# A change to a kernel

A Trainium2 kernel in raw Bass. Each change is traced through the code before it is run; then its result is given, and at the end why.

## The inputs

From the reference program:

~~~python
D_MODEL = 1024
BATCH = 1
SEQ = 256
DEPTH = 1
ATTN_HEADS = 8
ATTN_HEAD_DIM = 64
ATTN_WIDTH = ATTN_HEADS * ATTN_HEAD_DIM
MOBA_BLOCK = 256
MOBA_TOP_K = 3
Q_BLOCK = 128
MLSTM_HEADS = 4
MLSTM_HEAD_DIM = 128
MLSTM_WIDTH = MLSTM_HEADS * MLSTM_HEAD_DIM
MLSTM_CHUNK = 128
CONV_WIDTH = 4
FFN_HIDDEN = -(-8 * D_MODEL // (3 * 256)) * 256
NORM_EPS = 1e-6
IN_SPLITS = (ATTN_WIDTH, ATTN_WIDTH, ATTN_WIDTH,
             MLSTM_WIDTH, MLSTM_WIDTH, MLSTM_WIDTH, MLSTM_WIDTH,
             MLSTM_HEADS, MLSTM_HEADS, D_MODEL, D_MODEL)
IN_WIDTH = sum(IN_SPLITS)
kernel_name = 'hybrid_moba_mlstm_swiglu'
_drawn_inputs = setup_inputs
def setup_inputs(seed: int = 0) -> dict:
    key = jax.random.key(seed)
    ks = jax.random.split(key, 16)
    f32 = jnp.float32
    nrm = lambda k, shp: jax.random.normal(k, shp, f32)
    return {
        'x': nrm(ks[0], (BATCH, SEQ, D_MODEL)),
        'mix_norm_g': 1.0 + 0.02 * nrm(ks[1], (DEPTH, D_MODEL)),
        'w_in': nrm(ks[2], (DEPTH, D_MODEL, IN_WIDTH)) * D_MODEL ** -0.5,
        'conv_qk': nrm(ks[3], (DEPTH, CONV_WIDTH, 2 * MLSTM_WIDTH)) * CONV_WIDTH ** -0.5,
        'b_igate': 0.1 * nrm(ks[4], (DEPTH, MLSTM_HEADS)),
        'b_fgate': jnp.linspace(3.0, 6.0, MLSTM_HEADS, dtype=f32)[None, :] + 0.1 * nrm(ks[5], (DEPTH, MLSTM_HEADS)),
        'mlstm_norm_g': 1.0 + 0.02 * nrm(ks[6], (DEPTH, MLSTM_WIDTH)),
        'w_out_attn': nrm(ks[7], (DEPTH, ATTN_WIDTH, D_MODEL)) * ATTN_WIDTH ** -0.5,
        'w_out_mlstm': nrm(ks[8], (DEPTH, MLSTM_WIDTH, D_MODEL)) * MLSTM_WIDTH ** -0.5,
        'w_o': nrm(ks[9], (DEPTH, D_MODEL, D_MODEL)) * D_MODEL ** -0.5,
        'ffn_norm_g': 1.0 + 0.02 * nrm(ks[10], (DEPTH, D_MODEL)),
        'w_ffn_gate': nrm(ks[11], (DEPTH, D_MODEL, FFN_HIDDEN)) * D_MODEL ** -0.5,
        'w_ffn_up': nrm(ks[12], (DEPTH, D_MODEL, FFN_HIDDEN)) * D_MODEL ** -0.5,
        'w_ffn_down': nrm(ks[13], (DEPTH, FFN_HIDDEN, D_MODEL)) * FFN_HIDDEN ** -0.5,
        'final_norm_g': 1.0 + 0.02 * nrm(ks[14], (D_MODEL,)),
    }
def setup_inputs(seed=0):
    import zlib
    import numpy as np
    out = dict(_drawn_inputs(seed))
    spreads = {}
    factors = {'mix_norm_g': 2.738,
     'b_igate': 64.0,
     'mlstm_norm_g': 5.43,
     'ffn_norm_g': 4.402,
     'final_norm_g': 8.265}
    for name, (base, spread) in spreads.items():
        noise = np.random.default_rng([zlib.crc32(name.encode()), seed]).standard_normal(out[name].shape)
        drawn = base * np.exp(spread * noise) if base else spread * noise
        out[name] = jnp.asarray(drawn.astype(out[name].dtype))
    for name, factor in factors.items():
        out[name] = (out[name] * factor).astype(out[name].dtype)
    return out
~~~

## The kernel

This version passes the check below. Parts that the changes do not touch are left out, as marked.

~~~python
from contextlib import ExitStack
import concourse.bass as bass
from concourse import mybir
ALU = mybir.AluOpType
ACT = mybir.ActivationFunctionType
F32 = mybir.dt.float32
F32R = mybir.dt.float32r
BF16 = mybir.dt.bfloat16
P = 128
S = 256
T = S // P
D = 1024
KT = D // P
H_A, D_A = 8, 64
H_M, D_M = 4, 128
W_A, W_M = H_A * D_A, H_M * D_M
CONV = 4
F = 2816
EPS = 1e-6
MASKED = -1e30
LOWEST = -3.0e38
Q_A, K_A, V_A = 0, W_A, 2 * W_A
Q_M = 3 * W_A
K_M, V_M, O_M = Q_M + W_M, Q_M + 2 * W_M, Q_M + 3 * W_M
I_M = Q_M + 4 * W_M
G_A = I_M + 2 * H_M
G_M = G_A + D
CH = 2048
RAW = 3
RING = 6
BLOCKS = [Q_M, K_M, Q_A, K_A, V_A, V_M, O_M, G_A, G_A + 512, G_M, G_M + 512]
FEATURE_MAJOR = 4
GATES = 7
NB = len(BLOCKS)
C_OUT = 2 * NB
C_WO = C_OUT + 4
C_FFN = C_WO + 4
FG = F // 256
FIRST = 0
QUARTERS = tuple(slice(D // 4 * n, D // 4 * (n + 1)) for n in range(4))
HALVES = (slice(0, D // 2), slice(D // 2, D))
WARM = 23
AHEAD = 4
def slot_of(c):
    return c % RING
def build(nc, x, mix_norm_g, w_in, conv_qk, b_igate, b_fgate, mlstm_norm_g, w_out_attn,
# ... lines 47 to 56 left out
    with ExitStack() as ctx:
        def sb(name, shape, dt=F32):
            return ctx.enter_context(nc.sbuf_tensor(name, shape, dt))
        def sem(name):
            return ctx.enter_context(nc.semaphore(name))
# ... lines 62 to 67 left out
        yT_lo = sb("yT_lo", [P, 8, S], F32R)
# ... lines 69 to 77 left out
        ident = sb("ident", [P, P])
# ... lines 79 to 85 left out
        rcol = sb("rcol", [P, 16])
# ... lines 87 to 113 left out
        wif = yT_hi[:, :, :].rearrange("p f n -> p (f n)")[:, 0:KT * 100].rearrange("p (k n) -> p k n", k=KT)
        row_i, row_f, row_l, row_b = (o_sb[0:H_M, n * S:(n + 1) * S] for n in range(4))
        row_m, row_e = (v_ml[0:H_M, n * S:(n + 1) * S] for n in range(2))
        row_one = w_ml[0:H_M, 0:S]
        wif_pad = w_ml[:, 512:512 + KT * 36].rearrange("p (k n) -> p k n", k=KT)
        wif_raw = w_ml[:, 1024:1024 + KT * 8].rearrange("p (k n) -> p k n", k=KT)
        dist = w_ml[:, 1100:1100 + 384]
        sel = pT[0:36, :, :].rearrange("p e n -> p (e n)")[:, 0:512]
        sel_r = yT_lo[0:36, 0:2, :].rearrange("p f n -> p (f n)")
        m_rows = yT_lo[0:36, 2, :]
        pp = ctx.enter_context(nc.psum_tensor("pp", [P, 4, 512], F32))
        pa = ctx.enter_context(nc.psum_tensor("pa", [P, 4, 512], F32))
        xT = [pa[:, k % 4, k // 4 * S:(k // 4 + 1) * S] for k in range(KT)]
        def score_bank(p, e):
            return pa[:, 2 * (1 - p % 2) + e, :]
        def pT_of(p):
            return (region_a[:, 0:768].rearrange("p (e n) -> p e n", e=2) if p == 1 else pT)
        NUM_BANK = (3, 0, 1, 3)
        def conv_in(ft):
            return pp[:, ft, 0:S] if ft < 4 else k_in[:, ft - 4, :]
# ... lines 134 to 150 left out
        chunk_used = sem("chunk_used")
        ones_set = sem("ones_set")
        pool_step = sem("pool_step")
        ident_set = sem("ident_set")
        wif_zeroed = sem("wif_zeroed")
        sel_set = sem("sel_set")
        sel_r_set = sem("sel_r_set")
        mrow_hi_set = sem("mrow_hi_set")
        mrow_lo_set = sem("mrow_lo_set")
        alibi_set = sem("alibi_set")
        sumsq_done = sem("sumsq_done")
        rstd_done = sem("rstd_done")
        normed = sem("normed")
        squares_warm = sem("squares_warm")
        first_half_loaded = sem("first_half_loaded")
        row_hi = [sem(f"row_hi{k}") for k in range(3)]
        meansq_set = sem("meansq_set")
        quarter_normed = sem("quarter_normed")
        first_half_lo = sem("first_half_lo")
# ... lines 170 to 178 left out
        proj_free = [sem(f"proj_free{s}") for s in range(2)]
# ... lines 180 to 190 left out
        exp_m_done = sem("exp_m_done")
        cols_turned = sem("cols_turned")
        m_spread = sem("m_spread")
        rcol_set = sem("rcol_set")
# ... lines 195 to 197 left out
        w_ready = sem("w_ready")
# ... lines 199 to 254 left out
        def as_source(ap, src):
            return ap.rearrange("p (k n) -> p k n", n=src.shape[-1])
        @block.sync
        def _(sp):
            def load(c, src):
                if c >= RAW:
                    sp.wait_ge(lo_ready, c - RAW + 1)
                if c == RAW:
                    sp.wait_ge(first_half_lo, 1)
                if c == 0:
                    sp.dma_start(as_source(w_raw[:, 0, 0:CH // 2], src), src[:, 0:2]).then_inc(first_half_loaded, 16)
                    sp.dma_start(as_source(w_raw[:, 0, CH // 2:CH], src), src[:, 2:4]).then_inc(chunk_loaded[0], 16)
                else:
                    sp.dma_start(as_source(w_raw[:, c % RAW, :], src), src).then_inc(chunk_loaded[c % RAW], 16)
# ... lines 269 to 307 left out
            def link(ins):
                steps[0] += 1
                ins.then_inc(pool_step, 1)
                pool.wait_ge(pool_step, steps[0])
            def rsqrt(n):
                pool.wait_ge(sumsq_done, 2 * n - 3)
                link(nc.gpsimd.tensor_scalar(meansq[:, n:n + 1], sumsq[:, 2 * n:2 * n + 1], EPS, None, ALU.add))
                pool.wait_ge(sumsq_done, 2 * n - 2)
                link(nc.gpsimd.tensor_tensor(meansq[:, n:n + 1], meansq[:, n:n + 1],
                                             sumsq[:, 2 * n + 1:2 * n + 2], ALU.add))
                nc.gpsimd.tensor_tensor(rstd[:, n:n + 1], meansq[:, n:n + 1], minus_half[:, 0:1],
                                        ALU.pow).then_inc(rstd_done, 1)
# ... lines 320 to 363 left out
            def out_gain(t, h):
                pool.wait_ge(x3_done[2 * t + h], 1)
                nc.gpsimd.tensor_tensor(rb_t[:, t, HALVES[h]], x_t[:, t, HALVES[h]], gain_fin[:, HALVES[h]], ALU.mult
                                        ).then_inc(gained[2 * t + h], 1)
            def out_rsqrt(t):
                pool.wait_ge(x3_meansq_set[t], 1)
                nc.gpsimd.tensor_tensor(rstd[:, 4 + t:5 + t], meansq[:, 4 + t:5 + t], minus_half[:, 0:1],
                                        ALU.pow).then_inc(rstd_done, 1)
# ... lines 372 to 376 left out
        def _(act):
            def split_hi(c):
                act.wait_ge(chunk_loaded[c % RAW], 16 * (c // RAW + 1))
                if c >= RING:
                    act.wait_ge(chunk_used, c - RING + 1)
                nc.scalar.activation(w_hi[:, slot_of(c), :], w_raw[:, c % RAW, :], ACT.Copy).then_inc(hi_ready, 1)
            def square(n, h, wait, value):
                act.wait_ge(wait, value)
                if n > 2 or h:
                    act.wait_ge(sumsq_done, 2 * n + h - 4)
                half = slice(512 * h, 512 * (h + 1))
                nc.scalar.activation(o_sb[:, half], x_t[:, n % 2, half], ACT.Square, scale=D ** -0.5,
                                     accum_out=sumsq[:, 2 * n + h:2 * n + h + 1]).then_inc(sumsq_done, 1)
            def turn_hi(e, t, banks):
                for b in range(2):
                    act.wait_ge(turned, 2 * e + b + 1)
                    nc.scalar.activation(hT_hi[:, 4 * b:4 * b + 4, t * P:(t + 1) * P],
                                         banks[b].rearrange("p (k n) -> p k n", k=4), ACT.Copy).then_inc(hT_hi_set, 1)
            def tap3(n):
                if n < 2:
                    act.wait_ge(chunk_used, 2)
                else:
                    act.wait_ge(k_in_set, n - 1)
                if n == 0:
                    act.wait_ge(vcol_set, 1)
                for ft in (2 * n, 2 * n + 1):
                    col = 4 + 3 * 8 + ft
                    ins = nc.scalar.activation(qk_m[:, ft, :], conv_in(ft), ACT.Copy, scale=vcol[:, col:col + 1])
                ins.then_inc(tap3_done, 1)
            def copy_k_in(h):
                act.wait_ge(chunk_used, 3 + h)
                nc.scalar.activation(k_in[:, 2 * h:2 * h + 2, :], pa[:, 2 * h:2 * h + 2, S:2 * S], ACT.Copy
                                     ).then_inc(k_in_rest, 1)
            def copy_rest(c):
                b, h = divmod(c, 2)
                act.wait_ge(chunk_used, c + 1)
                ft = 4 * (b - 2) + 2 * h
                nc.scalar.activation(qk_a[:, ft:ft + 2, :], pp[:, 2 * h:2 * h + 2, S:2 * S], ACT.Copy
                                     ).then_inc(qk_rest, 1)
            def read_block(b, dst, func):
                for t in range(T):
                    if t == 0:
                        act.wait_ge(tile0_done, b - FEATURE_MAJOR + 1)
                    else:
                        act.wait_ge(chunk_used, 2 * b + 2)
                    nc.scalar.activation(dst(t), pp[:, 2 * (b % 2) + t, :], func).then_inc(proj_free[b % 2], 1)
            def read_gate(b):
                n = b - GATES
                read_block(b, lambda t: (ra_t, rb_t)[n // 2][:, t, 512 * (n % 2):512 * (n % 2 + 1)], ACT.Sigmoid)
            def softmax_exp(p):
                act.wait_ge(nsmax_set, p + 1)
                for e in range(2):
                    for lo, hi, q in ((0, 128, 0), (128, 384, 1)):
                        n = 4 * p + 2 * e + q
                        part = prob[:, p % 2, e, lo:hi]
                        ins = nc.scalar.activation(part, part, ACT.Exp, bias=nsmax[:, n:n + 1],
                                                   scale=D_A ** -0.5, accum_out=ssum[:, n:n + 1])
                ins.then_inc(exp_done, 1)
            def copy_pT(p):
                act.wait_ge(prob_turned, p + 1)
                if p == 0:
                    act.wait_ge(m_spread, 1)
                elif p == 1:
                    act.wait_ge(qk_m_done, H_M)
                else:
                    act.wait_ge(pv_done, (1, 3)[p - 2])
                for e in range(2):
                    ins = nc.scalar.activation(pT_of(p)[:, e, :], score_bank(p, e)[:, 0:384], ACT.Copy)
                ins.then_inc(pT_set, 1)
            def ya_hi(p):
                act.wait_ge(pv_done, p + 1)
                nc.scalar.activation(yT_hi[:, p, :], pa[:, 2, p % 2 * S:(p % 2 + 1) * S], ACT.Copy).then_inc(ya_hi_set, 1)
            def ya_hi_first():
                act.wait_ge(pv_done, 2)
                nc.scalar.activation(yT_hi[:, 0:2, :], pa[:, 0, :].rearrange("p (f n) -> p f n", f=2), ACT.Copy
                                     ).then_inc(ya_hi_set, 2)
            def norm_half1(t):
                act.wait_ge(rstd_done, t + 1)
                nc.scalar.activation(rb_t[:, t, HALVES[1]], x_t[:, t, HALVES[1]], ACT.Copy, scale=rstd[:, t:t + 1]
                                     ).then_inc(half1_normed, 1)
            def xT_hi(k):
                act.wait_ge(turned, k + 1)
                nc.scalar.activation(hT_hi[:, k, :], xT[k], ACT.Copy, scale=gcol[:, k:k + 1]).then_inc(hT_hi_set, 1)
            act.dma_start(gain_rows, mix_norm_g.rearrange("a (k p) -> (a k) p", p=P)).then_inc(gain_loaded, 16)
            act.wait_ge(squares_warm, 1)
# ... lines 462 to 473 left out
            act.wait_ge(first_half_loaded, 16)
            nc.scalar.activation(w_hi[:, 0, 512:1024], w_raw[:, 0, 512:1024], ACT.Copy).then_inc(row_hi[1], 1)
            for k in range(1, 4):
                xT_hi(k)
# ... lines 478 to 482 left out
            for c in range(2, AHEAD):
                split_hi(c)
                if c == 2:
                    act.wait_ge(wif_padded, 2)
                    nc.scalar.activation(wif[:, :, 0:36], wif_pad, ACT.Copy).then_inc(wif_hi_set, 1)
                    nc.scalar.activation(wif[:, :, 36:64], wif_pad[:, :, 4:32], ACT.Copy).then_inc(wif_hi_set, 1)
            for c in range(C_OUT):
                if c == 1:
                    act.wait_ge(sel_set, 1)
                    nc.scalar.activation(sel_r, sel, ACT.Copy).then_inc(sel_r_set, 1)
                    nc.scalar.activation(m_rows, sel[:, 0:S], ACT.Copy, scale=0.0).then_inc(sel_r_set, 1)
                if c == 3:
                    act.wait_ge(scans_done, 1)
                    nc.scalar.activation(m_rows[0:H_M, :], row_m, ACT.Copy).then_inc(mrow_hi_set, 1)
                    nc.scalar.activation(row_e, row_e, ACT.Exp, scale=-1.0).then_inc(exp_m_done, 1)
                    tap3(2)
                if c in (4, 5):
                    for n in ((0, 1, 2), (3,))[c - 4]:
                        act.wait_ge(conv_step, 6 * (n + 1))
                        nc.scalar.activation(qk_m[:, 2 * n:2 * n + 2, :], qk_m[:, 2 * n:2 * n + 2, :],
                                             ACT.Silu).then_inc(silu_done, 1)
                if c == 5:
                    act.wait_ge(m_spread, 1)
                    act.wait_ge(rcol_set, 1)
                    act.wait_ge(alibi_set, 2)
                    for h in range(H_M):
                        neg_m = pa[:, 2 + h // 2, (h % 2) * S:(h % 2 + 1) * S]
                        nc.scalar.activation(wm[:, h, 0:S], neg_m, ACT.Exp, bias=rcol[:, h:h + 1]
                                             ).then_inc(w_exp_done, 1)
                        nc.scalar.activation(wm[:, h, S:384], neg_m[:, 128:256], ACT.Exp,
                                             bias=rcol[:, 4 + h:5 + h]).then_inc(w_exp_done, 1)
                if c == 10:
                    softmax_exp(0)
                    softmax_exp(1)
                if c == 12:
                    copy_pT(0)
                    copy_pT(1)
                if c == 14:
                    ya_hi_first()
                    softmax_exp(2)
                if c == 15:
# ... lines 524 to 539 left out
                if c == 1:
                    tap3(0)
                    tap3(1)
                    act.wait_ge(gate_rows_set, 1)
                    nc.scalar.activation(row_l, row_l, ACT.Exp).then_inc(exp1_done, 1)
                    act.wait_ge(exp1_done, 1)
                    nc.scalar.activation(row_l, row_l, ACT.Ln, bias=1.0).then_inc(log_done, 1)
                elif c == 2:
                    copy_k_in(0)
                    copy_k_in(1)
                elif c == 4:
                    copy_rest(5)
                elif c == 7:
                    copy_rest(7)
                elif c == 9:
                    read_block(4, lambda t: va[:, t], ACT.Copy)
                elif c in (16, 18, 20):
                    read_gate(c // 2 - 1)
                if c == 21:
                    read_gate(NB - 1)
                    for b in range(2):
                        act.wait_ge(ym_turned, b + 1)
                        for f in range(2):
                            h = 2 * b + f
# ... lines 564 to 592 left out
            def hidden(i, g):
                def two(ap):
                    return ap[:, g % 2, :].rearrange("p (f n) -> p f n", f=2)
                act.wait_ge(chunk_used, i * 6 + (C_FFN + 3 * g))
                if i is not FIRST:
                    act.wait_ge(a_lo_set, i * 2 + (g - 1))
                nc.scalar.activation(two(hid), pa[:, 0:2, S:2 * S], ACT.Copy).then_inc(gate_rest, 1)
                act.wait_ge(chunk_used, i * 6 + (C_FFN + 3 * g + 1))
                nc.scalar.activation(two(up_sum), pa[:, 2:4, S:2 * S], ACT.Copy).then_inc(up_rest, 1)
                act.wait_ge(gate_summed, i * 2 + g)
                nc.scalar.activation(hid[:, g % 2, :], hid[:, g % 2, :], ACT.Silu).then_inc(silu_f_done, 1)
# ... lines 604 to 621 left out
            def out_square(n, ready, cols):
                act.wait_ge(ready, 1)
                if n:
                    act.wait_ge(x3_squares, n)
                nc.scalar.activation(o_sb[:, 0:cols.stop - cols.start], x_t[:, n // 2, cols], ACT.Square, scale=D ** -0.5,
                                     accum_out=sumsq[:, 8 + n:9 + n]).then_inc(x3_squares, 1)
            def out_scale(t, h, ready):
                act.wait_ge(gained[2 * t + h], 1)
                act.wait_ge(rstd_done, 5 + t)
                nc.scalar.activation(rb_t[:, t, HALVES[h]], rb_t[:, t, HALVES[h]], ACT.Copy, scale=rstd[:, 4 + t:5 + t]
                                     ).then_inc(ready, 1)
# ... lines 633 to 642 left out
        def _(dve):
            steps = [0]
            def link(ins):
                steps[0] += 1
                ins.then_inc(dve_step, 1)
                dve.wait_ge(dve_step, steps[0])
            def split_lo(c):
                dve.wait_ge(hi_ready, c + 1)
                nc.vector.tensor_tensor(w_lo[:, slot_of(c), :], w_raw[:, c % RAW, :],
                                        w_hi[:, slot_of(c), :].bitcast(F32), ALU.subtract).then_inc(lo_ready, 1)
            def turn_lo(e, t, banks):
                for b, bank in enumerate(banks):
                    dve.wait_ge(hT_hi_set, 2 * e + b + 1)
                    part = (slice(None), slice(4 * b, 4 * b + 4), slice(t * P, (t + 1) * P))
                    nc.vector.tensor_tensor(hT_lo[part], bank.rearrange("p (k n) -> p k n", k=4),
                                            hT_hi[part].bitcast(F32), ALU.subtract).then_inc(hT_lo_set, 1)
            def conv(n):
                dve.wait_ge(tap3_done, n + 1)
                for s in range(1, CONV):
                    for f in range(2):
                        ft = 2 * n + f
                        col = 4 + (CONV - 1 - s) * 8 + ft
                        step = 6 * n + 2 * (s - 1) + f
                        if s > 1:
                            dve.wait_ge(conv_step, step - 1)
                        ins = nc.vector.scalar_tensor_tensor(
                            out=qk_m[:, ft, s:S], in0=conv_in(ft)[:, 0:S - s],
                            scalar=vcol[:, col:col + 1], in1=qk_m[:, ft, s:S], op0=ALU.mult, op1=ALU.add)
                        ins.then_inc(conv_step, 1)
            def k_in_sum(h):
                dve.wait_ge(k_in_rest, h + 1)
                nc.vector.tensor_tensor(k_in[:, 2 * h:2 * h + 2, :], pa[:, 2 * h:2 * h + 2, 0:S],
                                        k_in[:, 2 * h:2 * h + 2, :], ALU.add).then_inc(k_in_set, 1)
            def qk_sum(c):
                b, h = divmod(c, 2)
                dve.wait_ge(qk_rest, c - 3)
                ft = 4 * (b - 2) + 2 * h
                nc.vector.tensor_tensor(qk_a[:, ft:ft + 2, :], pp[:, 2 * h:2 * h + 2, 0:S], qk_a[:, ft:ft + 2, :],
                                        ALU.add).then_inc(proj_free[h], 1)
            def score_w(h):
                dve.wait_ge(qk_m_done, h + 1)
                if h == 0:
                    dve.wait_ge(w_masked, 2)
                nc.vector.scalar_tensor_tensor(out=wm[:, h, :], in0=pa[:, h, 0:384], scalar=D_M ** -0.5,
                                               in1=wm[:, h, :], op0=ALU.mult, op1=ALU.mult).then_inc(w_ready, 1)
            def score_max(p):
                dve.wait_ge(alibi_set, 2)
                if p >= 2:
                    dve.wait_ge(prob_turned, p - 1)
                for e in range(2):
                    dve.wait_ge(scores_done, 2 * p + e + 1)
                    for lo, hi, q in ((0, 128, 0), (128, 384, 1)):
                        n = 4 * p + 2 * e + q
                        ins = nc.vector.tensor_tensor_reduce(
                            out=prob[:, p % 2, e, lo:hi], in0=score_bank(p, e)[:, lo:hi],
                            in1=alibi[:, 2 * p + e, lo:hi], scale=1.0, scalar=LOWEST, op0=ALU.add,
                            op1=ALU.max, accum_out=smax[:, n:n + 1])
                    ins.then_inc(scores_read, 1)
                dve.wait_ge(scores_read, 2 * p + 2)
                nc.vector.tensor_scalar(nsmax[:, 4 * p:4 * p + 4], smax[:, 4 * p:4 * p + 4], -D_A ** -0.5, None,
                                        ALU.mult).then_inc(nsmax_set, 1)
            def prob_scale(p):
                dve.wait_ge(exp_done, p + 1)
                link(nc.vector.reciprocal(sinv[:, 4 * p:4 * p + 4], ssum[:, 4 * p:4 * p + 4]))
                for e in range(2):
                    for lo, hi, q in ((0, 128, 0), (128, 384, 1)):
                        n = 4 * p + 2 * e + q
                        part = prob[:, p % 2, e, lo:hi]
                        ins = nc.vector.tensor_scalar(part, part, sinv[:, n:n + 1], None, ALU.mult)
                ins.then_inc(prob_ready, 1)
            def ya_lo(p):
                dve.wait_ge(ya_hi_set, p + 1)
                nc.vector.tensor_tensor(yT_lo[:, p, :], pa[:, 2, p % 2 * S:(p % 2 + 1) * S], yT_hi[:, p, :].bitcast(F32),
                                        ALU.subtract).then_inc(ya_lo_set, 1)
            def ya_lo_first():
                dve.wait_ge(ya_hi_set, 2)
                nc.vector.tensor_tensor(yT_lo[:, 0:2, :], pa[:, 0, :].rearrange("p (f n) -> p f n", f=2),
                                        yT_hi[:, 0:2, :].bitcast(F32), ALU.subtract).then_inc(ya_lo_set, 2)
            def head_out(h):
                dve.wait_ge(num_done, h + 1)
                if h == 0:
                    dve.wait_ge(proj_free[0], 6)
                both = pa[:, NUM_BANK[h], 0:2 * (D_M + 1)].rearrange("p (t n) -> p t n", t=T)
                link(nc.vector.scalar_tensor_tensor(
                    out=den[:, 2 * h:2 * h + 2], in0=both[:, :, D_M], scalar=-1.0,
                    in1=rcol[:, 8:16].rearrange("p (t h) -> p t h", t=T)[:, :, h], op0=ALU.mult, op1=ALU.max))
                link(nc.vector.tensor_tensor(den[:, 2 * h:2 * h + 2], both[:, :, D_M], den[:, 2 * h:2 * h + 2],
                                             ALU.max))
                link(nc.vector.reciprocal(dinv[:, 2 * h:2 * h + 2], den[:, 2 * h:2 * h + 2]))
                for t in range(T):
                    part = o_t[:, t, h * D_M:(h + 1) * D_M]
                    ins = nc.vector.scalar_tensor_tensor(
# ... lines 735 to 744 left out
            def merge(t, n):
                if t == 0 and n == 0:
                    dve.wait_ge(proj_free[0], 10)
                    dve.wait_ge(proj_free[1], 8)
                if t == 0:
                    dve.wait_ge(mixed, n + 3)
                else:
                    dve.wait_ge(chunk_used, C_OUT + n + 3)
                part = (slice(None), t, slice(512 * n, 512 * (n + 1)))
                link(nc.vector.tensor_tensor(ra_t[part], (pa, pp)[t][:, 2 * n, :], ra_t[part], ALU.mult))
                link(nc.vector.tensor_tensor(rb_t[part], (pa, pp)[t][:, 2 * n + 1, :], rb_t[part], ALU.mult))
                nc.vector.tensor_tensor(ra_t[part], ra_t[part], rb_t[part], ALU.add).then_inc(merged, 1)
            def residual(t, n, bank, done, value, ready):
                half = slice(512 * n, 512 * (n + 1))
                dve.wait_ge(done, value)
                nc.vector.tensor_tensor(x_t[:, t, half], bank, x_t[:, t, half], ALU.add).then_inc(ready, 1)
            def norm(n, gain):
                t = n % 2
                dve.wait_ge(rstd_done, n + 1)
                for h in range(2):
                    half = slice(512 * h, 512 * (h + 1))
                    nc.vector.scalar_tensor_tensor(out=rb_t[:, t, half], in0=x_t[:, t, half],
                                                   scalar=rstd[:, n:n + 1], in1=gain[:, half],
                                                   op0=ALU.mult, op1=ALU.mult).then_inc(normed, 1)
            def xT_lo(k):
                dve.wait_ge(hT_hi_set, k + 1)
                nc.vector.scalar_tensor_tensor(out=hT_lo[:, k, :], in0=xT[k], scalar=gcol[:, k:k + 1],
                                               in1=hT_hi[:, k, :].bitcast(F32), op0=ALU.mult, op1=ALU.subtract
                                               ).then_inc(hT_lo_set, 1)
            for t in range(T):
# ... lines 775 to 779 left out
                nc.vector.tensor_tensor_reduce(
                    out=o_sb[:, 512:1024], in0=x_t[:, t, HALVES[1]], in1=x_t[:, t, HALVES[1]], scale=1.0 / D,
                    scalar=EPS, op0=ALU.mult, op1=ALU.add, accum_out=meansq[:, t:t + 1]).then_inc(square_dve, 1)
                dve.wait_ge(square_act, t + 1)
                dve.wait_ge(square_dve, t + 1)
# ... lines 785 to 807 left out
            nc.vector.tensor_tensor(w_lo[:, 0, 0:CH // 2], w_raw[:, 0, 0:CH // 2],
                                    w_hi[:, 0, 0:CH // 2].bitcast(F32), ALU.subtract).then_inc(first_half_lo, 1)
            dve.wait_ge(row_hi[2], 1)
            dve.wait_ge(hi_ready, 1)
            nc.vector.tensor_tensor(w_lo[:, 0, CH // 2:CH], w_raw[:, 0, CH // 2:CH],
                                    w_hi[:, 0, CH // 2:CH].bitcast(F32), ALU.subtract).then_inc(lo_ready, 1)
            dve.wait_ge(wif_loaded, 16)
            dve.wait_ge(wif_zeroed, 1)
# ... lines 816 to 825 left out
            for c in range(C_OUT):
# ... lines 827 to 835 left out
                if c == 2:
                    dve.wait_ge(log_done, 1)
                    dve.wait_ge(ones_set, 1)
                    link(nc.vector.scalar_tensor_tensor(out=row_f, in0=row_f, scalar=0.0, in1=row_l,
                                                        op0=ALU.min, op1=ALU.subtract))
                    link(nc.vector.tensor_tensor_scan(row_b, row_one, row_f, 0.0, ALU.mult, ALU.add))
                    link(nc.vector.tensor_tensor(row_i, row_i, row_b, ALU.subtract))
                    link(nc.vector.tensor_tensor_scan(row_m, row_one, row_i, 0.0, ALU.mult, ALU.max))
                    nc.vector.tensor_tensor(row_e, row_b, row_m, ALU.add).then_inc(scans_done, 1)
                    dve.wait_ge(mrow_hi_set, 1)
                    dve.wait_ge(sel_r_set, 2)
                    nc.vector.tensor_tensor(m_rows[32:32 + H_M, :], row_m, m_rows[0:H_M, :].bitcast(F32),
                                            ALU.subtract).then_inc(mrow_lo_set, 1)
                    k_in_sum(0)
                    k_in_sum(1)
                if c == 4:
                    qk_sum(5)
                elif c == 5:
                    qk_sum(6)
                if c == 8:
                    for h in range(H_M):
                        score_w(h)
                if c == 10:
                    score_max(0)
                    score_max(1)
                if c == 11:
                    prob_scale(0)
                    prob_scale(1)
                if c == 12:
                    dve.wait_ge(cols_turned, 1)
                    dve.wait_ge(m_spread, 1)
                    nc.vector.memset(vm[:, :, :, D_M:D_M + 1], 1.0).then_inc(v_ml_set, 1)
                    for t in range(T):
                        if t == 0:
                            dve.wait_ge(tile0_done, 2)
                        else:
                            dve.wait_ge(chunk_used, 2 * 5 + 2)
                        nc.vector.tensor_copy(vm[:, t, :, 0:D_M],
                                              pp[:, 2 + t, :].rearrange("p (h n) -> p h n", h=H_M)
                                              ).then_inc(proj_free[1], 1)
                if c == 14:
                    ya_lo_first()
# ... lines 878 to 894 left out
                        for t in range(T):
                            part = o_t[:, t, h * D_M:(h + 1) * D_M]
                            n = 2 * h + t
                            ins = nc.vector.tensor_scalar(part, part, mv[:, n, 0:1], lnr[:, n:n + 1],
                                                          ALU.subtract, ALU.mult)
                    ins.then_inc(y_normed, 1)
                if c == 3:
                    conv(3)
                    dve.wait_ge(cols_turned, 1)
                    nc.vector.tensor_copy(rcol[:, :], pp[:, 1, 0:16]).then_inc(rcol_set, 1)
                split_lo(c + AHEAD)
                if c == 1:
                    conv(0)
                    conv(1)
                elif c == 2:
                    conv(2)
                    qk_sum(4)
                elif c == 7:
                    qk_sum(7)
# ... lines 914 to 951 left out
            first = hid[:, 0, :].rearrange("p (t n) -> p t n", t=T)
            nc.vector.tensor_tensor(first, pa[:, 2:4, 256:512], first, ALU.mult).then_inc(prod_done, 1)
            split_lo(C_FFN + 6)
            dve.wait_ge(a_hi_set, 1)
            nc.vector.tensor_tensor(yT_lo[:, 0:2, :], pp[:, 3, :].rearrange("p (f n) -> p f n", f=2),
                                    yT_hi[:, 0:2, :].bitcast(F32), ALU.subtract).then_inc(a_lo_set, 1)
            split_lo(C_FFN + 7)
            def hidden(i, g):
                def two(ap):
                    return ap[:, g % 2, :].rearrange("p (f n) -> p f n", f=2)
# ... lines 962 to 971 left out
                nc.vector.tensor_tensor(yT_lo[part], hid[:, g % 2, :].rearrange("p (f n) -> p f n", f=2),
                                        yT_hi[part].bitcast(F32), ALU.subtract).then_inc(a_lo_set, 1)
            hidden(FIRST, 1)
            with dve.Fori(1, (FG - 1) // 2) as i:
# ... lines 976 to 985 left out
            def out_meansq(t, squares, first, rest):
                dve.wait_ge(x3_squares, squares)
                nc.vector.scalar_tensor_tensor(out=meansq[:, 4 + t:5 + t], in0=first, scalar=EPS, in1=rest,
                                               op0=ALU.add, op1=ALU.add).then_inc(x3_meansq_set[t], 1)
# ... lines 990 to 1004 left out
            nc.vector.tensor_tensor_reduce(
                out=o_sb[:, 512:512 + D // 4], in0=x_t[last], in1=x_t[last], scale=1.0 / D, scalar=sumsq[:, 10:11],
                op0=ALU.mult, op1=ALU.add, accum_out=meansq[:, 5:6]).then_inc(x3_rest_square, 1)
            dve.wait_ge(x3_rest_square, 1)
            out_meansq(1, 4, sumsq[:, 11:12], meansq[:, 5:6])
# ... lines 1010 to 1016 left out
        def _(pe):
            mm = nc.tensor.matmul
            def all_tiles(c, w_part, x_part, k):
                for f in range(4):
                    o = 512 * (k % 4) + f * P
                    ins = mm(pp[:, f, 0:S], w_part[:, c, o:o + P], x_part[:, k, :],
                             start=(k == 0 and w_part is w_hi and x_part is hT_hi),
                             stop=(k == KT - 1 and w_part is w_lo))
                return ins
            def split_chunk(c, banks):
                s = slot_of(c)
                for f in range(2):
                    if c == 6 and f == 1:
                        pe.wait_ge(rcol_set, 1)
                    w = [slice(k * 256 + f * P, k * 256 + (f + 1) * P) for k in range(KT)]
                    for k in range(KT):
                        mm(banks[:, f, :], w_hi[:, s, w[k]], hT[:, k], start=(k == 0), stop=False)
                    for k in range(KT):
                        ins = mm(banks[:, f, 0:S], w_lo[:, s, w[k]], hT_hi[:, k, :], start=False,
                                 stop=(k == KT - 1))
                return ins
            def token_product(o, aT_hi, aT_lo, k, t, w, s, start, stop):
                tok = slice(t * P, (t + 1) * P)
                mm(o, aT_hi[:, k, tok], w_hi[:, s, w], start=start, stop=False)
                mm(o, aT_lo[:, k, tok], w_hi[:, s, w], start=False, stop=False)
                return mm(o, aT_hi[:, k, tok], w_lo[:, s, w], start=False, stop=stop)
            def turn(src, banks, halves):
                for b, bank in enumerate(banks):
                    pe.wait_ge(normed, halves + b + 1)
                    for k in range(4):
                        n = 4 * b + k
                        ins = nc.tensor.transpose(bank[:, k * P:(k + 1) * P], src[:, n * P:(n + 1) * P], ident[:, :])
                    ins.then_inc(turned, 1)
            pe.wait_ge(ident_set, 1)
            for n in range(WARM):
                if n == WARM // 2:
                    pe.wait_ge(gain_loaded, 16)
                    nc.tensor.transpose(pa[:, 3, 0:KT], gain_rows, ident[0:KT, 0:KT]).then_inc(gain_turned, 1)
                nc.tensor.transpose(pp[:, 0, 0:P], ident[:, :], ident[:, :])
            pe.wait_ge(gcol_set, 1)
            pe.wait_ge(vec_loaded, 32)
            nc.tensor.transpose(pp[:, 1, S:S + 36], vec_rows, ident[0:36, 0:36]).then_inc(vec_turned, 1)
            def turn_x(t, h):
                if h == 1:
                    pe.wait_ge(half1_normed, t + 1)
                elif t == 0:
                    pe.wait_ge(half0_normed, 1)
                for k in range(4 * h, 4 * h + 4):
                    if t == 1 and k in (0, 2):
                        pe.wait_ge(quarter_normed, k // 2 + 1)
                    ins = nc.tensor.transpose(xT[k][:, t * P:(t + 1) * P], rb_t[:, t, k * P:(k + 1) * P], ident[:, :])
                    if t == 1:
                        ins.then_inc(turned, 1)
# ... lines 1070 to 1072 left out
            def gates():
                pe.wait_ge(wif_hi_set, 2)
                pe.wait_ge(wif_lo_set, 1)
                for k in range(KT):
                    mm(pa[0:100, 2, 0:S], wif[:, k, :], hT_hi[:, k, :], start=(k == 0), stop=False)
                    ins = mm(pa[0:100, 2, 0:S], wif[:, k, :], hT_lo[:, k, :], start=False, stop=(k == KT - 1))
                ins.then_inc(gates_done, 1)
            def gate_columns():
                pe.wait_ge(scans_done, 1)
                pe.wait_ge(k_in_set, 2)
                pe.wait_ge(sel_r_set, 2)
                pe.wait_ge(mrow_lo_set, 1)
                for h in range(H_M):
                    ins = mm(pa[:, 2 + h // 2, (h % 2) * S:(h % 2 + 1) * S], sel_r[:, h * P:(h + 1) * P], m_rows,
                             start=True, stop=True)
                ins.then_inc(m_spread, 1)
                pe.wait_ge(exp_m_done, 1)
                pe.wait_ge(proj_free[0], 1)
                for n, row in enumerate((row_i, row_e)):
                    for t in range(T):
                        ins = nc.tensor.transpose(pp[:, 1, 8 * n + 4 * t:8 * n + 4 * t + 4],
                                                  row[:, t * P:(t + 1) * P], ident[0:H_M, 0:H_M])
                ins.then_inc(cols_turned, 1)
            def mlstm_scores(h):
                if h == 0:
                    pe.wait_ge(silu_done, 4)
                    pe.wait_ge(rcol_set, 1)
                    pe.wait_ge(w_exp_done, 2 * H_M)
                q, k = qk_m[:, h, :], qk_m[:, H_M + h, :]
                mm(pa[:, h, 0:S], k[:, 0:P], q, start=True, stop=True)
                mm(pa[:, h, S:384], k[:, P:S], q[:, P:S], start=True, stop=True).then_inc(qk_m_done, 1)
            def scores(p):
                if p == 0:
                    pe.wait_ge(w_ready, H_M)
                    pe.wait_ge(proj_free[0], 2)
                    pe.wait_ge(proj_free[1], 2)
                if p == 2:
                    pe.wait_ge(pT_set, 1)
                if p == 3:
                    pe.wait_ge(ya_lo_set, 2)
                for e in range(2):
                    half = slice(e * D_A, (e + 1) * D_A)
                    q, k = qk_a[half, p, :], qk_a[half, 4 + p, :]
                    mm(score_bank(p, e)[:, 0:P], q[:, 0:P], k[:, 0:P], start=True, stop=True)
                    mm(score_bank(p, e)[:, P:384], q[:, P:S], k, start=True, stop=True).then_inc(scores_done, 1)
            def prob_turn(p):
                pe.wait_ge(prob_ready, p + 1)
                pe.wait_ge(scores_read, 2 * p + 2)
                for e in range(2):
                    for n in range(3):
                        ins = nc.tensor.transpose(score_bank(p, e)[:, n * P:(n + 1) * P],
                                                  prob[:, p % 2, e, n * P:(n + 1) * P], ident[:, :])
                ins.then_inc(prob_turned, 1)
            def pv(p):
                pe.wait_ge(pT_set, max(p + 1, 2))
                if p == 0:
                    pe.wait_ge(proj_free[0], 4)
                elif p == 3:
                    pe.wait_ge(ya_lo_set, 3)
# ... lines 1132 to 1138 left out
            def numerators(h):
                if h == 0:
                    pe.wait_ge(w_ready, H_M)
                    pe.wait_ge(v_ml_set, 1)
                    pe.wait_ge(proj_free[1], 4)
                elif h == 3:
                    pe.wait_ge(num_read, 1)
# ... lines 1146 to 1149 left out
                mm(bank[:, n:2 * n], wm[:, h, P:S], vm[:, 0, h, :], start=True, stop=False)
                mm(bank[:, n:2 * n], wm[:, h, S:384], vm[:, 1, h, :], start=False, stop=True).then_inc(num_done, 1)
            def ym_turn():
                pe.wait_ge(y_normed, 1)
                for b in range(2):
                    for f in range(2):
                        for t in range(T):
                            h = 2 * b + f
                            ins = nc.tensor.transpose(pa[:, 1 + 2 * b, f * S + t * P:f * S + (t + 1) * P],
                                                      o_t[:, t, h * D_M:(h + 1) * D_M], ident[:, :])
                    ins.then_inc(ym_turned, 1)
            for c in range(C_OUT):
# ... lines 1162 to 1187 left out
                elif b < FEATURE_MAJOR:
                    if b == 2:
                        pe.wait_ge(conv_step, 6 * (h + 1))
                    else:
                        pe.wait_ge(proj_free[h], 1)
                    split_chunk(c, pp[:, 2 * h:2 * h + 2, :]).then_inc(chunk_used, 1)
                else:
                    for t in range(T):
                        if h == 0 and b < 6:
                            pe.wait_ge(proj_free[b % 2], 2)
                        elif h == 0:
                            pe.wait_ge(proj_free[b % 2], 2 * (b // 2 - 1) - 1 + t)
                        for k in range(4):
                            ins = token_product(pp[:, 2 * (b % 2) + t, :], hT_hi, hT_lo, 4 * h + k, t,
# ... lines 1202 to 1205 left out
                    ins.then_inc(chunk_used, 1)
                if c == 1:
                    gates()
                elif c == 5:
                    gate_columns()
                elif c == 7:
                    for h in range(H_M):
                        mlstm_scores(h)
                elif c == 9:
                    scores(0)
                    scores(1)
                elif c == 11:
                    prob_turn(0)
                    prob_turn(1)
                elif c == 13:
                    pv(0)
                    pv(1)
                    scores(2)
                elif c == 15:
# ... lines 1225 to 1234 left out
            def turn_merged(t, banks):
                for n, bank in enumerate(banks):
                    pe.wait_ge(merged, 2 * t + n + 1)
                    for k in range(4):
                        part = ra_t[:, t, 512 * n + k * P:512 * n + (k + 1) * P]
                        ins = nc.tensor.transpose(bank[:, k * P:(k + 1) * P], part, ident[:, :])
                    ins.then_inc(turned, 1)
            for m, t in ((0, 0), (0, 1), (1, 0), (1, 1)):
# ... lines 1243 to 1245 left out
                elif m == 0:
                    ym_turn()
                    pe.wait_ge(proj_free[0], 10)
                    pe.wait_ge(proj_free[1], 8)
                elif t == 0:
                    pe.wait_ge(ym_lo_set, 2)
# ... lines 1252 to 1293 left out
            def down(a, s, t, k, start, stop):
                for n in range(2):
                    ins = token_product(pp[:, 2 * t + n, :], yT_hi, yT_lo, 2 * a + k, t,
                                        slice(1024 * k + 512 * n, 1024 * k + 512 * (n + 1)), s, start, stop)
                return ins
# ... lines 1299 to 1340 left out
_INS = ['x', 'mix_norm_g', 'w_in', 'conv_qk', 'b_igate', 'b_fgate', 'mlstm_norm_g', 'w_out_attn',
        'w_out_mlstm', 'w_o', 'ffn_norm_g', 'w_ffn_gate', 'w_ffn_up', 'w_ffn_down', 'final_norm_g']
def kernel(**inputs):
# ... lines 1344 to 1348 left out
    for name in _INS:
        a = np.ascontiguousarray(inputs[name])
        arrays[f"in_{name}"] = a
        args.append(nc.dram_tensor(f"in_{name}", a.shape, mybir.dt.from_np(a.dtype), kind="ExternalInput").ap())
    args.append(nc.dram_tensor("out_x", (1, S, D), F32, kind="ExternalOutput").ap())
# ... lines 1354 to 1356 left out
~~~

## The check

Each version is built for the chip and then run in the instruction-level simulator with its race detector on. The run must end, and the outputs must be finite and agree with the reference within bounds. A version can fail by a data race, a semaphore race, a deadlock, NaN or inf, wrong values, a read of memory that it has not written, or a refusal by the build. The simulator fills memory that was never written with NaN and refuses most reads of bytes that still belong to an earlier tile.

## Change 1, to the kernel above

~~~diff
--- before.py
+++ after.py
@@ -120,7 +120,8 @@
         dist = w_ml[:, 1100:1100 + 384]
         sel = pT[0:36, :, :].rearrange("p e n -> p (e n)")[:, 0:512]
         sel_r = yT_lo[0:36, 0:2, :].rearrange("p f n -> p (f n)")
-        m_rows = yT_lo[0:36, 2, :]
+        sel_cols = sel_r.rearrange("p (h n) -> p h n", h=H_M)[:, :, 0]
+        m_rows, i_rows, e_rows = (yT_lo[0:36, n, :] for n in (2, 3, 4))
         pp = ctx.enter_context(nc.psum_tensor("pp", [P, 4, 512], F32))
         pa = ctx.enter_context(nc.psum_tensor("pa", [P, 4, 512], F32))
         xT = [pa[:, k % 4, k // 4 * S:(k // 4 + 1) * S] for k in range(KT)]
@@ -157,6 +158,11 @@
         sel_r_set = sem("sel_r_set")
         mrow_hi_set = sem("mrow_hi_set")
         mrow_lo_set = sem("mrow_lo_set")
+        irow_hi_set = sem("irow_hi_set")
+        irow_lo_set = sem("irow_lo_set")
+        erow_hi_set = sem("erow_hi_set")
+        erow_lo_set = sem("erow_lo_set")
+        e_cols_turned = sem("e_cols_turned")
         alibi_set = sem("alibi_set")
         sumsq_done = sem("sumsq_done")
         rstd_done = sem("rstd_done")
@@ -490,11 +496,14 @@
                 if c == 1:
                     act.wait_ge(sel_set, 1)
                     nc.scalar.activation(sel_r, sel, ACT.Copy).then_inc(sel_r_set, 1)
-                    nc.scalar.activation(m_rows, sel[:, 0:S], ACT.Copy, scale=0.0).then_inc(sel_r_set, 1)
+                    nc.scalar.activation(yT_lo[0:36, 2:4, :], sel.rearrange("p (f n) -> p f n", f=2), ACT.Copy,
+                                         scale=0.0).then_inc(sel_r_set, 1)
+                    nc.scalar.activation(e_rows, sel[:, 0:S], ACT.Copy, scale=0.0).then_inc(sel_r_set, 1)
                 if c == 3:
                     act.wait_ge(scans_done, 1)
+                    act.wait_ge(sel_r_set, 3)
                     nc.scalar.activation(m_rows[0:H_M, :], row_m, ACT.Copy).then_inc(mrow_hi_set, 1)
-                    nc.scalar.activation(row_e, row_e, ACT.Exp, scale=-1.0).then_inc(exp_m_done, 1)
+                    nc.scalar.activation(i_rows[0:H_M, :], row_i, ACT.Copy).then_inc(irow_hi_set, 1)
                     tap3(2)
                 if c in (4, 5):
                     for n in ((0, 1, 2), (3,))[c - 4]:
@@ -511,6 +520,7 @@
                                              ).then_inc(w_exp_done, 1)
                         nc.scalar.activation(wm[:, h, S:384], neg_m[:, 128:256], ACT.Exp,
                                              bias=rcol[:, 4 + h:5 + h]).then_inc(w_exp_done, 1)
+                    nc.scalar.activation(row_e, row_e, ACT.Exp, scale=-1.0).then_inc(exp_m_done, 1)
                 if c == 10:
                     softmax_exp(0)
                     softmax_exp(1)
@@ -551,6 +561,8 @@
                     copy_rest(5)
                 elif c == 7:
                     copy_rest(7)
+                    act.wait_ge(exp_m_done, 1)
+                    nc.scalar.activation(e_rows[0:H_M, :], row_e, ACT.Copy).then_inc(erow_hi_set, 1)
                 elif c == 9:
                     read_block(4, lambda t: va[:, t], ACT.Copy)
                 elif c in (16, 18, 20):
@@ -722,6 +734,7 @@
                 dve.wait_ge(num_done, h + 1)
                 if h == 0:
                     dve.wait_ge(proj_free[0], 6)
+                    dve.wait_ge(rcol_set, 2)
                 both = pa[:, NUM_BANK[h], 0:2 * (D_M + 1)].rearrange("p (t n) -> p t n", t=T)
                 link(nc.vector.scalar_tensor_tensor(
                     out=den[:, 2 * h:2 * h + 2], in0=both[:, :, D_M], scalar=-1.0,
@@ -843,9 +856,12 @@
                     link(nc.vector.tensor_tensor_scan(row_m, row_one, row_i, 0.0, ALU.mult, ALU.max))
                     nc.vector.tensor_tensor(row_e, row_b, row_m, ALU.add).then_inc(scans_done, 1)
                     dve.wait_ge(mrow_hi_set, 1)
-                    dve.wait_ge(sel_r_set, 2)
+                    dve.wait_ge(sel_r_set, 3)
                     nc.vector.tensor_tensor(m_rows[32:32 + H_M, :], row_m, m_rows[0:H_M, :].bitcast(F32),
                                             ALU.subtract).then_inc(mrow_lo_set, 1)
+                    dve.wait_ge(irow_hi_set, 1)
+                    nc.vector.tensor_tensor(i_rows[32:32 + H_M, :], row_i, i_rows[0:H_M, :].bitcast(F32),
+                                            ALU.subtract).then_inc(irow_lo_set, 1)
                     k_in_sum(0)
                     k_in_sum(1)
                 if c == 4:
@@ -855,9 +871,15 @@
                 if c == 8:
                     for h in range(H_M):
                         score_w(h)
+                    dve.wait_ge(erow_hi_set, 1)
+                    nc.vector.tensor_tensor(e_rows[32:32 + H_M, :], row_e, e_rows[0:H_M, :].bitcast(F32),
+                                            ALU.subtract).then_inc(erow_lo_set, 1)
                 if c == 10:
                     score_max(0)
                     score_max(1)
+                    dve.wait_ge(e_cols_turned, 1)
+                    nc.vector.tensor_scalar(rcol[:, 8:16], pa[:, 1, 384:392], -1.0, None, ALU.mult
+                                            ).then_inc(rcol_set, 1)
                 if c == 11:
                     prob_scale(0)
                     prob_scale(1)
@@ -901,7 +923,7 @@
                 if c == 3:
                     conv(3)
                     dve.wait_ge(cols_turned, 1)
-                    nc.vector.tensor_copy(rcol[:, :], pp[:, 1, 0:16]).then_inc(rcol_set, 1)
+                    nc.vector.tensor_scalar(rcol[:, 0:8], pa[:, 0, 0:8], -1.0, None, ALU.mult).then_inc(rcol_set, 1)
                 split_lo(c + AHEAD)
                 if c == 1:
                     conv(0)
@@ -1026,8 +1048,6 @@
             def split_chunk(c, banks):
                 s = slot_of(c)
                 for f in range(2):
-                    if c == 6 and f == 1:
-                        pe.wait_ge(rcol_set, 1)
                     w = [slice(k * 256 + f * P, k * 256 + (f + 1) * P) for k in range(KT)]
                     for k in range(KT):
                         mm(banks[:, f, :], w_hi[:, s, w[k]], hT[:, k], start=(k == 0), stop=False)
@@ -1080,19 +1100,23 @@
             def gate_columns():
                 pe.wait_ge(scans_done, 1)
                 pe.wait_ge(k_in_set, 2)
-                pe.wait_ge(sel_r_set, 2)
+                pe.wait_ge(sel_r_set, 3)
                 pe.wait_ge(mrow_lo_set, 1)
                 for h in range(H_M):
                     ins = mm(pa[:, 2 + h // 2, (h % 2) * S:(h % 2 + 1) * S], sel_r[:, h * P:(h + 1) * P], m_rows,
                              start=True, stop=True)
                 ins.then_inc(m_spread, 1)
-                pe.wait_ge(exp_m_done, 1)
-                pe.wait_ge(proj_free[0], 1)
-                for n, row in enumerate((row_i, row_e)):
-                    for t in range(T):
-                        ins = nc.tensor.transpose(pp[:, 1, 8 * n + 4 * t:8 * n + 4 * t + 4],
-                                                  row[:, t * P:(t + 1) * P], ident[0:H_M, 0:H_M])
+                pe.wait_ge(irow_lo_set, 1)
+                for t in range(T):
+                    ins = mm(pa[:, 0, 4 * t:4 * t + 4], i_rows[:, t * P:(t + 1) * P], sel_cols, start=True, stop=True)
                 ins.then_inc(cols_turned, 1)
+            def denominator_columns():
+                pe.wait_ge(w_ready, H_M)
+                pe.wait_ge(erow_lo_set, 1)
+                for t in range(T):
+                    ins = mm(pa[:, 1, 384 + 4 * t:384 + 4 * t + 4], e_rows[:, t * P:(t + 1) * P], sel_cols,
+                             start=True, stop=True)
+                ins.then_inc(e_cols_turned, 1)
             def mlstm_scores(h):
                 if h == 0:
                     pe.wait_ge(silu_done, 4)
@@ -1212,6 +1236,7 @@
                     for h in range(H_M):
                         mlstm_scores(h)
                 elif c == 9:
+                    denominator_columns()
                     scores(0)
                     scores(1)
                 elif c == 11:
~~~

### Trace

1. Hunks in order.
   - Names: `sel_cols`, a [36, 4] view of `sel_r` at column 0 of each head's 128; `i_rows`, `e_rows` at `yT_lo` planes 3 and 4. Five new semaphores.
   - ACT c=1: zeroes planes 2:4, then plane 4; `sel_r_set` now reaches 3. ACT c=3: waits for 3, copies `row_i` into `i_rows`; the Exp of `row_e` moves to the end of c=5. ACT c=7: copies `row_e` into `e_rows`.
   - DVE: `head_out` waits `rcol_set` 2; c=2 writes the low part of `i_rows` at 32:36; c=8 does so for `e_rows`; c=10 fills `rcol[:, 8:16]` from `pa` bank 1, columns 384:392; c=3 fills `rcol[:, 0:8]` from `pa` bank 0, columns 0:8.
   - PE: the c=6 wait goes; `gate_columns` uses matmuls into bank 0; `denominator_columns` is added at c=9 before `scores(0)`.

2. Values. The spread `sel_r[:, h*P:(h+1)*P]` against `m_rows` is read as `neg_m`, so each selector column holds -1 at rows h and 32+h. The lines that fill `sel` are left out, but the use as exp(-m + bias) fixes the sign. The new matmul computes `i_rows[:, tok].T @ sel_cols`, [128, 4] = -(hi + lo), and the copy multiplies by -1.0. Column 4t+h matches `rcol[:, h]` and `rcol[:, 4+h]`; 8+4t+h matches the "(t h)" view in `head_out`. Hi plus lo keeps nearly all fp32 bits. Values and order agree.

3. Are all 36 rows of each operand written? Rows 4..31 come from the `scale=0.0` copies: [36, 2, 256] from a 512-wide `sel` for planes 2 and 3, [36, 256] for plane 4. `sel` is complete by `sel_set`, the condition the old zeroing used. Rows 0:4 and 32:36 follow from ACT and DVE. Zeros times other heads' finite values add nothing.

4. Order of zeroing and refill. ACT c=3 has `act.wait_ge(sel_r_set, 3)`, all three c=1 writes. DVE waits for 3 before writing 32:36, and PE waits for 3 before its matmuls. The three increments are all ACT's, and 3 is the total, so no partial set meets it.

5. Inputs of `i_rows`. `row_i` is last changed by a linked subtract before `scans_done`; ACT reads it after `scans_done`. DVE waits `irow_hi_set` 1, subtracts, and increments `irow_lo_set`, which PE awaits. May `o_sb` be overwritten under these reads? ACT at c=5 waits `rcol_set` 1, which follows `cols_turned`, which follows `irow_lo_set`; the ACT writes of `o_sb` that come after that point are ordered. Closed.

6. Does DVE c=2 stall for ever on `irow_hi_set`? ACT reaches c=3 after c=2, whose `split_hi(6)` needs raw chunk 6 and so `lo_ready` 4. Chunks up to 3 are split before or early in the loop. On ACT the `row_i` copy precedes `tap3(2)`, which waits `k_in_set` 1; DVE produces `k_in_set` only after the wait. The order is right on both sides, so no cycle forms.

7. Bank 0 at c=5. `pe.wait_ge(k_in_set, 2)` orders the matmuls behind both DVE sums, and these followed the ACT copies via `k_in_rest`. DVE reads 0:8 after `cols_turned`. PE's next bank-0 write is `mlstm_scores(0)`, behind `rcol_set` 1. Meanwhile ACT reads banks 2 and 3 only. No shared bank.

8. Removed waits. The c=6 `rcol_set` wait and the `proj_free[0], 1` in `gate_columns` guarded `pp[:, 1, 0:16]`, now unused. Chunk 6 (b=3, h=0) still has `pe.wait_ge(proj_free[h], 1)` for the DVE read of banks 0:2 by `qk_sum(4)`. The removed `exp_m_done` wait guarded `row_e`, which PE no longer reads.

9. Moved Exp. ACT at c=5 transforms `row_e` in place after `scans_done` seen at c=3. At c=7 it waits `exp_m_done` 1 before reading, so same-engine visibility is covered. DVE c=8 waits `erow_hi_set`, which follows that chain. Could the `vm` memset at DVE c=12, which writes into the V region and waits only `cols_turned` and `m_spread`, hit `row_e` too soon? DVE c=10 already waited `e_cols_turned`, hence `erow_lo_set` and the ACT copy before it. Closed.

10. Cycle test around c=7 to c=10. ACT c=7 waits `chunk_used` 8 in `copy_rest(7)`, PE's chunk 7. PE then runs `mlstm_scores`, needing `silu_done` 4, `w_exp_done` 8 and `rcol_set` 1, from ACT c=5 and DVE c=3. DVE c=8 runs `score_w`, then waits `erow_hi_set` from ACT c=7. PE chunk 9 was split at DVE c=5, so PE reaches `denominator_columns`; its waits are met by DVE c=8. DVE c=10 waits for `e_cols_turned`, which PE issues before the scores already awaited. No loop.

11. Bank 1 at c=9. `w_ready` 4 ends DVE's reads of 0:384. Both matmuls use start=True on disjoint columns, and `scores(1)` e=1 then starts in the same bank. The Trainium skill (PSUM) says such a start clears bits, not data, so 384:392 survive; no matmul accumulates onto them. DVE reads after `score_max(1)` awaited `scores_done` 4, so PE has finished bank 1. PE next writes it in `prob_turn(1)`, behind `prob_ready` 2 from a DVE instruction later on the strict FIFO queue, itself behind linked steps. No collision.

12. Lifetime of the planes. `sel_r` sits in planes 0:2; `ya_lo_first` overwrites them after `ya_hi_set` 2, from `pv_done` 2 on PE after c=9, and MATMULs complete in program order. Plane 3 is rewritten by `ya_lo(3)`, later still. Plane 4's later writer is in left-out lines, for outputs of `ym_turn`, after c=9. Whether earlier left-out code puts something else in planes 3 or 4 cannot be seen.

13. Operand legality. DVE inputs are both at partition 0 and the output at 32, one quadrant for the two inputs as the Trainium skill (VectorE) asks. The PSUM reads have one PSUM input. The matmuls are K=36, M=128, N=4, with a moving step of 128 elements in F32R. The skill calls non-contiguous PSUM patterns slow, but states no rule against a strided F32R SBUF operand; an unprinted rule of the builder here remains the main doubt.

14. `rcol_set` waits: ACT and PE need 1, for columns 0:8; only `head_out` uses 8:16 and it waits 2. DVE makes both increments in order. Weighing all this, no race, cycle or wrong column was found. The riskiest access is bank 1 columns 384:392 across the scores, closed by `dve.wait_ge(e_cols_turned, 1)` and the `prob_ready` wait in `prob_turn`. The forecast is a pass, with a build refusal of the strided narrow F32R matmul as the remaining risk.

Verdict before the run: it passes the check (chance of passing: 77 in 100).

### Result

The version failed with a data race.

~~~text
PsumBankConflict: PSUM bank conflict (core 0): PE WRITE(pa) and the earlier PE WRITE(pa) both use PSUM bank 5, partitions 0-31, and nothing orders them: the earlier instruction is PE instruction #409 and engine PE is only synchronized with PE instructions through #359. PSUM collision: two Tensor Engine matmuls from different row tiles (stationary operands at SBUF partitions 0 and 64, tiling mode 64x128) write the same PSUM bank quadrant (partitions 0-127 and 0-127) without ordering. The PE array runs different row tiles of one tiling mode concurrently; on trn2 this is NRT error 1004 (PSUM_COLLISION) at 4 or more fp32 columns per matmul and silently wrong sums at 1-2 columns.
Prior Instruction I-1709 :  PE Matmult out=[dt.float32@pa_set+900:[[2048, 128], [1, 4]]] in=[dt.float32r@yT_lo_set:[[2048, 36], [128, 4]], dt.float32r@yT_lo_set+1152:[[2048, 36], [1, 128]]] start_tensor_calc=True stop_tensor_calc=True tile_size=(64, 128) tile_position=(0, 0)  update:S[e_cols_turned]++1
Current Instruction I-1719 :  PE Matmult out=[dt.float32@pa_set+512:[[2048, 128], [1, 128]]] in=[dt.float32@region_b_set+132352:[[2048, 64], [1, 128]], dt.float32@region_b_set+131328:[[2048, 64], [1, 128]]] start_tensor_calc=True stop_tensor_calc=True tile_size=(64, 128) tile_position=(64, 0) 
~~~

## Trying a fix

The message names two PE writes of bank 5, which is `pa` bank 1. Instruction #409 is the second matmul of `denominator_columns`: offset 900 = 512 + 384 + 4, operands at partition 0, K=36, hence tile (0, 0) of size 64x128. The later write, at offset 512, is `scores(1)` with e=1: `score_bank(1, 1)` is bank 1, and `half` starts at partition 64, hence tile (64, 0). Queue order does not keep different row tiles apart, and PE is synchronized only through #359. The added call before `scores(0)`, into columns 384:392, set it off. `scores(0)` uses banks 2 and 3. A repair must complete #409 before that write. Waiting for `rcol_set` 2 would deadlock, since DVE first awaits `scores_done` 4. `e_cols_turned` suffices; `gate_columns` has no such successor.

~~~diff
--- before.py
+++ after.py
@@ -1131,4 +1131,6 @@
                     pe.wait_ge(proj_free[0], 2)
                     pe.wait_ge(proj_free[1], 2)
+                if p == 1:
+                    pe.wait_ge(e_cols_turned, 1)
                 if p == 2:
                     pe.wait_ge(pT_set, 1)
~~~

The increment sits on the last denominator matmul, and matmuls complete in program order, so the wait covers both before `scores(1)` touches bank 1. It needs only PE work already issued, so it adds no cycle, and `e_cols_turned` stays at 1 for the DVE wait. The score matmuls leave columns 384:392 intact. What remains is a fault hidden behind this one, in left-out users of `yT_lo` planes 3 and 4 or bank 1; a pass is likely. Chance of passing: 88 in 100.

The patched version passed the check.

The pass confirms that the wait removes the conflict and that no cycle follows; the patched version was not run on a chip. It cures the fault and gives up overlap of `scores(1)`, e=0 included, with the denominator matmuls. "A repair must complete #409" is too strong: keeping the pair off one bank would do. `gate_columns` does have a successor in bank 3, `scores(0)` e=1, ordered by the `w_exp_done` wait in `mlstm_scores`.

## Why change 1 failed

The rule comes from the message and the Trainium skill's PSUM page: software must order writes of different row tiles into one bank, and disjoint columns do not help. Before the change, `w_ready` covered bank 1's earlier writer. The page measured errors at 4 columns and up. This pair was not run on a chip; the six matmuls between the two may keep them apart, but nothing in the code guarantees it.

The trace in hindsight. Step 11 went wrong. It saw that "`scores(1)` e=1 then starts in the same bank", but tested only `has_written` bits and DVE accesses, and closed with "No collision." It did not ask whether two writes by PE itself need ordering. Step 12's "MATMULs complete in program order" serves the lifetime of the SBUF planes, but does not keep two row tiles out of one bank at once. It is also why one wait on the last denominator matmul covers both in the patched version.

Step 14 named bank 1 columns 384:392 as the riskiest access, the right place, but credited waits that order DVE and later PE work, not this pair. The doubt left in step 13, a build refusal of the strided F32R operand, did not come about: the patched version keeps that operand and passes.

To carry over. When a change adds a matmul of fewer than 128 contraction rows to a PSUM bank, compare its operands' start partition and tiling mode with those of every neighbouring matmul writing the same bank and quadrant; different row tiles of one tiling mode there must be ordered, by a wait (a new one or one already in place) or an explicit drain, even on one engine and on disjoint columns.
